# A change to a kernel

A Trainium2 kernel in raw Bass. Each change is traced through the code before it is run; then its result is given, and at the end why.

## The inputs

From the reference program:

~~~python
D_MODEL = 1024
BATCH = 1
SEQ = 1024
DEPTH = 1
CHUNK = 64
Q_BLOCK = 128
PLE_DIM = 256
D_FF = 4 * D_MODEL
EPS = 1e-6
GLA_HEADS = 4
GLA_DK = D_MODEL // 16
GLA_DV = D_MODEL // 8
GLA_GATE_RANK = 16
GLA_TAU = 16.0
GLA_WIDTH = GLA_HEADS * GLA_DV
MLA_HEADS = 8
MLA_NOPE = 64
MLA_ROPE = 32
MLA_V = 64
MLA_QK = MLA_NOPE + MLA_ROPE
MLA_Q_RANK = 256
MLA_KV_RANK = 128
MLA_WIDTH = MLA_HEADS * MLA_V
ROPE_THETA = 10000.0
D_MIX = GLA_WIDTH + MLA_WIDTH
IN_SPLITS = (GLA_HEADS * GLA_DK, GLA_HEADS * GLA_DK, GLA_WIDTH, GLA_GATE_RANK,
             GLA_WIDTH, MLA_Q_RANK, MLA_KV_RANK, MLA_ROPE)
D_IN = (GLA_HEADS * GLA_DK * 2 + GLA_WIDTH * 2 + GLA_GATE_RANK
        + MLA_Q_RANK + MLA_KV_RANK + MLA_ROPE)
POOL_WINDOWS = (2, 4, 8, 16)
N_POOL_GROUPS = len(POOL_WINDOWS)
POOL_WIDTH = D_MODEL // 2
POOL_GC = POOL_WIDTH // N_POOL_GROUPS
HEAD_DIM = 64
N_Q_HEADS = (D_MODEL // 2) // HEAD_DIM
N_KV_HEADS = 2
GROUP = N_Q_HEADS // N_KV_HEADS
WINDOW = 128
BLOCK = 128
def setup_inputs(seed=0):
    out = dict(first_inputs(seed))
    for name, value in second_inputs(seed + 1).items():
        if name != "x":
            out[name + "_2"] = value
    return out
def setup_inputs(seed=0):
    import zlib
    import numpy as np
    out = dict(_drawn_inputs(seed))
    spreads = {}
    factors = {'gla_gate_b': 2.89,
     'mla_q_norm': 6.879,
     'mla_kv_norm': 3.632,
     'qk_norm_q': 6.492,
     'qk_norm_k': 6.408,
     'ple_norm': 14.731,
     'b_ple_gate': 14.937,
     'b_in_2': 4.556,
     'attn_sinks_2': 8.0,
     'gla_gate_w2': 3.274,
     'gla_out_norm': 3.25}
    for name, (base, spread) in spreads.items():
        noise = np.random.default_rng([zlib.crc32(name.encode()), seed]).standard_normal(out[name].shape)
        drawn = base * np.exp(spread * noise) if base else spread * noise
        out[name] = __import__('jax').numpy.asarray(drawn.astype(out[name].dtype))
    for name, factor in factors.items():
        out[name] = (out[name] * factor).astype(out[name].dtype)
    return out
~~~

## The kernel

This version passes the check below. Parts that the changes do not touch are left out, as marked.

~~~python
import math
from contextlib import ExitStack
import concourse.bass as bass
import numpy as np
from concourse import mybir
F32 = mybir.dt.float32
F32R = mybir.dt.float32r
I32 = mybir.dt.int32
ACT = mybir.ActivationFunctionType
ALU = mybir.AluOpType
AX_X = mybir.AxisListType.X
P = 128
S = 1024
D = 1024
DT = D // P
HALF = 512
WIN = S // P
EPS = 1e-6
CHUNK = 64
GH, GDK, GDV, GRANK = 4, 64, 128, 16
# ... lines 21 to 26 stand in the diff
B_PP, B_WIN, B_WOUT, B_MLP1 = 0, 2, 18, 26
B_GATE, B_WIN2, B_MRG, B_WO2, B_MLP2, B_END = 90, 98, 108, 132, 140, 204
O_PP, O_WIN, O_WOUT, O_UP1, O_H1, O_GATE, O_WIN2, O_Y, O_WO2, O_UP2, O_H2 = (
    0, 2, 10, 18, 26, 58, 66, 74, 82, 90, 98)
C_ATTN, C_MLP, C_PLE, C_BPLE, C_MIXPRE, C_MIXPOST, C_MLPPRE, C_MLPPOST = range(0, 64, 8)
C_BIN, C_POOLS, C_GATEB, C_GOUT, C_QN, C_KVN, C_QKQ, C_QKK, C_SINK = 64, 90, 94, 96, 97, 99, 100, 101, 102
NCOL = 110
def build(nc, t):
    ctx = ExitStack()
    with ctx:
        base = (nc.sbuf_base + 31) // 32 * 32
        nc.bump_sbuf(int(207.75 * 1024) + base - nc.sbuf_base)
        def at(name, shape, kb, dt=F32):
            return nc.alloc_sbuf_tensor_at(name, shape, dt, offset=base + int(kb * 1024))
        def sem(name):
            return ctx.enter_context(nc.semaphore(name))
        XB, PB, QB_, WB, TB, RB, CB = 0, 32, 96, 160, 184, 192, 204
        X = at("X", [P, DT, S], XB)
        opP_hi, opP_lo = at("opP_hi", [P, DT, S], PB, F32R), at("opP_lo", [P, DT, S], PB + 32, F32R)
        opQ_hi, opQ_lo = at("opQ_hi", [P, DT, S], QB_, F32R), at("opQ_lo", [P, DT, S], QB_ + 32, F32R)
        w_stage = at("w_stage", [P, 2, 1024], WB)
        w_hi, w_lo = at("w_hi", [P, 2, 1024], WB + 8, F32R), at("w_lo", [P, 2, 1024], WB + 16, F32R)
        T = at("T", [P, 2, S], TB)
# ... lines 50 to 52 left out
        ones = at("ones", [P, P], CB)
        ident = at("ident", [P, P], CB + 0.5)
        col = at("col", [P, NCOL], CB + 1)
        small = at("small", [P, 64], CB + 1.5)
        eps_c, one_c, halfpi_c = small[:, 0:1], small[:, 1:2], small[:, 2:3]
# ... lines 58 to 60 left out
        Z = at("Z", [P, 16, S], QB_)
# ... lines 62 to 72 left out
        SC = at("SC", [P, 2, 2, WIN, P], XB + 16)
        reset = at("reset", [P, S], XB + 16)
# ... lines 75 to 98 stand in the diff
        swk = at("swk", [P, S], QB_ + 48)
        kpad = at("kpad", [P, P + S], QB_ + 52)
# ... lines 101 to 113 left out
        ps = ctx.enter_context(nc.psum_tensor("ps", [P, 8, HALF], F32))
        def banks(a, n):
            return ps[:, a:a + n, :].rearrange("p a b -> p (a b)")
        w_landed = [sem("w_landed0"), sem("w_landed1")]
        w_hi_done, w_lo_done = sem("w_hi_done"), sem("w_lo_done")
        mm_done, evac_done = sem("mm_done"), sem("evac_done")
# ... lines 120 to 126 stand in the diff
        relu_sq = sem("relu_sq")
        pp_back, gated, pp_used, x_upd = sem("pp_back"), sem("gated"), sem("pp_used"), sem("x_upd")
        y_stored = sem("y_stored")
        g = {n: sem("gla_" + n) for n in (
# ... lines 131 to 139 stand in the diff
        fin, x2_spilled = sem("fin"), sem("x2_spilled")
        def bc(ap, shape):
            return ap.to_broadcast(shape)
        class Link:
            def __init__(self, eng, steps):
                self.eng, self.steps, self.n = eng, steps, 0
            def __call__(self, ins):
# ... lines 147 to 152 stand in the diff
                    body(i * 2 + (b0 + j), i + b0 // 2, i * 2 + (n0 + j), j)
        block = ctx.enter_context(nc.Block())
        @block.sync
        def _(sp):
            def load(b, turn, n, slot):
                if not (isinstance(b, int) and b < 2):
                    sp.wait_ge(w_lo_done, b - 1)
                sp.dma_start(w_stage[:, slot, :], t["w_stream"][bass.ds(b * P, P), :]).then_inc(w_landed[slot], 16)
            load(0, 0, 0, 0)
            load(1, 0, 1, 1)
            stream(sp, 2, B_WOUT, load)
# ... lines 164 to 170 stand in the diff
                sp.wait_ge(m["nrm"], h * 2 + 2)
                if not isinstance(h, int) or h >= 1:
                    sp.wait_ge(m["rope"], h)
                sp.dma_start(SW[64:80, :, :], QK[80:96, slot, :, :]).then_inc(m["swap"], 16)
                sp.dma_start(SW[80:96, :, :], QK[64:80, slot, :, :]).then_inc(m["swap"], 16)
# ... lines 176 to 178 left out
            with sp.Fori(0, MH // 2 - 1) as i:
                head_weights(i * 2 + 2, 0)
                swap(i * 2 + 1, 1)
# ... lines 182 to 191 stand in the diff
            pool.dma_start(col[:, :], t["cols"]).then_inc(cst_landed, 16)
            pool.dma_start(ident[:, :], t["ident"]).then_inc(cst_landed, 16)
            pool.dma_start(p_f[:, :, :], t["pT"].rearrange("(k p) n -> p k n", p=P)).then_inc(p_landed, 16)
            for k in range(DT):
                pool.dma_start(X[:, k, :], t["xT"][k * P:(k + 1) * P, :]).then_inc(x_landed[k], 16)
# ... lines 197 to 210 left out
            pool.wait_ge(g["fin"], GH)
            pool.dma_start(wv_m[:, :], t["w_uv"]).then_inc(m["misc"], 16)
# ... lines 213 to 218 stand in the diff
            with pool.Fori(1, DT) as i:
                pool.wait_ge(pp_used, i)
                pool.wait_ge(pp_spilled, 16)
                pool.dma_start(T[:, 1, :], t["pp_spill"][bass.ds(i * P, P), :]).then_inc(pp_back, 16)
            pool.wait_ge(x_upd, DT)
# ... lines 224 to 259 left out
        def _(act):
# ... lines 261 to 272 left out
            def square(src, norm, n, waited=False):
                if not waited:
                    square_free(norm, n)
# ... lines 276 to 283 stand in the diff
            def inverse_root(norm, users_done):
# ... lines 285 to 287 left out
                act.activation(R[:, :], R[:, :], ACT.Exp, scale=-0.5).then_inc(r_done, 1)
# ... lines 289 to 322 left out
            for h in range(GH):
# ... lines 324 to 327 left out
                act.wait_ge(g["nst"], h + 1)
                root = head_root[h]
                link(act.activation(root, banks(2 * h, 2), ACT.Ln, scale=1.0 / GDV, bias=eps_c))
                act.activation(root, root, ACT.Exp, scale=-0.5).then_inc(g["rn"], 1)
# ... lines 332 to 337 stand in the diff
            for a, width in ((0, 256), (1, 128)):
# ... lines 339 to 404 stand in the diff
                act.wait_ge(evac_done, b + 1)
# ... lines 406 to 507 left out
            with act.Fori(0, 4) as i:
                for j in range(2):
                    for q in range(3):
                        o = 3 * j + q
                        next_high(i * 6 + (B_MRG + o), i * 3 + (B_MRG + o) // 2, o % 2)
                        if q < 2:
                            act.wait_ge(evac_done, i * 6 + (B_MRG + o + 1))
                            settle()
                            act.activation(T[:, q, :], T[:, q, :], ACT.Sigmoid,
                                           bias=one(col, i * 2 + (C_BIN + 10 + 8 * q + j))).then_inc(s["sig"], 1)
# ... lines 518 to 547 left out
        def _(v):
            link = Link(v, dve_step)
            def w_low(b, turn, slot):
                v.wait_ge(w_hi_done, b + 1)
                v.tensor_tensor(w_lo[:, slot, :], w_stage[:, slot, :], w_hi[:, slot, :].bitcast(F32), ALU.subtract)\
# ... lines 553 to 560 stand in the diff
                v.wait_ge(operand_hi, n + (count + 1))
                h = tile(hi, n).bitcast(F32)
                if cbase is None:
                    ins = v.tensor_tensor(tile(lo, n), src, h, ALU.subtract)
                else:
                    ins = v.scalar_tensor_tensor(tile(lo, n), src, one(col, n + cbase), h, ALU.mult, ALU.subtract)
                ins.then_inc(operand_ready, 1)
# ... lines 568 to 664 left out
            for h in range(GH):
                o, gr = Z[:, 4 + h, :], Z[:, 12 + h, :]
                v.wait_ge(g["rn"], h + 1)
                link(v.scalar_tensor_tensor(o, o, col[:, C_GOUT:C_GOUT + 1], head_root[h], ALU.mult, ALU.mult))
                v.wait_ge(g["sig"], h + 1)
# ... lines 670 to 675 stand in the diff
                v.wait_ge(m["r"], a + 1)
# ... lines 677 to 680 left out
                v.sem_inc(m["lat"], 1)
            v.wait_ge(m["misc"], 64)
            v.wait_ge(m["stat"], 2)
            rows = slice(64, 96)
# ... lines 685 to 694 left out
            pi32 = float(np.nextafter(np.float32(math.pi), np.float32(0)))
            v.tensor_scalar(ang[rows, :], ang[rows, :], pi32, -pi32, ALU.min, ALU.max).then_inc(m["angle"], 1)
# ... lines 697 to 772 stand in the diff
                add_square(1, n)
# ... lines 774 to 869 left out
                    v.tensor_tensor(z, z, sw, ALU.add).then_inc(s["rope"], 1)
                else:
                    v.wait_ge(s["zero"], 1)
                    v.tensor_tensor(kpad[:, P:P + S], Z2[:, 8, :], swk[:, :], ALU.add).then_inc(s["rope"], 1)
# ... lines 874 to 884 left out
                v.tensor_reduce(m8, S2[:, :, :], AX_X, ALU.max).then_inc(s["sc"], 1)
                v.wait_ge(s["sc"], n * 5 + 2)
                v.tensor_tensor(m8, m8, sink, ALU.max).then_inc(s["sc"], 1)
                v.wait_ge(s["sc"], n * 5 + 3)
                v.tensor_scalar(nm8, m8, -1.0, None, ALU.mult).then_inc(s["sc"], 1)
                v.wait_ge(s["sc"], n * 5 + 4)
                v.tensor_tensor(m8, sink, m8, ALU.subtract).then_inc(s["mx"], 1)
                v.wait_ge(s["exp"], n * 9 + 9)
                v.tensor_tensor(r8, d8, e8, ALU.add).then_inc(s["sc"], 1)
# ... lines 894 to 963 left out
            for k in range(DT):
                link(v.scalar_tensor_tensor(X[:, k, :], X[:, k, :], col[:, C_MLPPOST + k:C_MLPPOST + k + 1], R[:, :],
                                            ALU.mult, ALU.mult))
                v.wait_ge(x_landed[k], 48)
# ... lines 968 to 979 stand in the diff
                                           start=(x == 0 and weight is wh and operand is hi),
                                           stop=(x == len(ks) - 1 and weight is wl))
# ... lines 982 to 992 stand in the diff
                if norm:
# ... lines 994 to 1072 left out
            for h in range(GH):
                pr, r = h // 2, slice(64 * (h % 2), 64 * (h % 2) + 64)
                for w in range(WIN):
                    dst = banks(2 * h, 2)[:, w * P:(w + 1) * P]
# ... lines 1077 to 1090 left out
            for a, src in ((0, SQ[:, 0, :]), (1, SW[:, 0, :])):
                pe.wait_ge(m["sq"], 3)
                for half in range(2):
                    mm = pe.matmul(ps[:, 2 * a + half, :], ones[:, :], src[:, half * HALF:(half + 1) * HALF], start=True, stop=True)
# ... lines 1095 to 1186 stand in the diff
                    for off, hi, lo, ready in ((0, ahi, alo, lambda k: a0 + k + 1),
                                               (8, hhi, hlo, lambda k: gi * 8 + (h0 + k + 1))):
# ... lines 1189 to 1283 left out
    q, k, v, low, r, cq, ckv, kr = np.split(w_in, np.cumsum([256, 256, 512, 16, 512, 256, 128]), axis=1)
    z = np.zeros((D, 48), np.float32)
    misc = np.concatenate([low, z, kr, z[:, :32]], axis=1)
# ... lines 1287 to 1302 left out
    stream = np.concatenate(
        pp + [blocks(np.concatenate([cq, ckv, misc, q, k, v, r], axis=1)), blocks(w_out)]
        + mlp(f["w_mlp_up"][0], f["w_mlp_down"][0]) + [blocks(f["w_ple_gate"][0])]
        + [blocks(np.concatenate([w2[:, :512], q2, w2[:, 1024:1280]], axis=1))] + merge
        + [blocks(f["w_out_2"][0])] + mlp(f["w_up_2"][0], f["w_down_2"][0]), axis=0)
# ... lines 1308 to 1314 left out
    cols = np.concatenate(
        [vec(f[n][0]) for n in ("attn_norm", "mlp_norm", "ple_norm", "b_ple_gate")]
        + [vec(f[n][0]) for n in ("g_mix_pre_2", "g_mix_post_2", "g_mlp_pre_2", "g_mlp_post_2")]
        + [vec(np.concatenate([b2[:512], bq, b2[1024:]])), vec(f["pool_scale_2"][0]), vec(f["gla_gate_b"][0]),
           vec(f["gla_out_norm"][0]), vec(f["mla_q_norm"][0]), vec(f["mla_kv_norm"][0]),
           vec(f["qk_norm_q"][0]), vec(f["qk_norm_k"][0]), np.broadcast_to(f["attn_sinks_2"][0][None], (P, 8))], axis=1)
# ... lines 1321 to 1326 left out
    inv = (10000.0 ** (-np.arange(0, 32, 2, dtype=np.float32) / np.float32(32))).astype(np.float32)
# ... lines 1328 to 1361 left out
~~~

## The check

Each version is built for the chip and then run in the instruction-level simulator with its race detector on. The run must end, and the outputs must be finite and agree with the reference within bounds. A version can fail by a data race, a semaphore race, a deadlock, NaN or inf, wrong values, a read of memory that it has not written, or a refusal by the build. The simulator fills memory that was never written with NaN and refuses most reads of bytes that still belong to an earlier tile.

## Change 1, to the kernel above

~~~diff
--- before.py
+++ after.py
@@ -21,6 +21,9 @@
 NCH = S // CHUNK
 MH, NOPE, ROPE, QKD = 8, 64, 32, 96
 LEVELS = [32, 16, 8, 4, 2, 1]
+PIECES = [(qt, c0, min((qt + 1) * P - c0, HALF)) for qt in range(WIN) for c0 in range(0, (qt + 1) * P, HALF)]
+PIECES_T = [(half, kt, max(half * HALF, kt * P), (half + 1) * HALF - max(half * HALF, kt * P))
+            for half in range(2) for kt in range(4 * half + 4)]
 HD, NQ, NKV = 64, 8, 2
 POOL_W = (2, 4, 8, 16)
 NEG = -1e30
@@ -75,24 +78,23 @@
         decay = small[:, 8:40]
         head_root = [KE[:, 0, :], KE[:, 1, :], E[:, 0, :], E[:, 1, :]]
         head_gate = [Bc[:, 0, :], Bc[:, 1, :], QX[:, 0, :], QX[:, 1, :]]
-        QK = at("QK", [P, 2, 2, S], PB)
-        SQ = at("SQ", [P, 2, S], PB + 16)
-        SW = at("SW", [P, 2, S], PB + 24)
-        RR = at("RR", [P, 2, S], PB + 32)
-        CT, SN = at("CT", [P, S], PB + 40), at("SN", [P, S], PB + 44)
-        PR = at("PR", [P, 2, S], PB + 48)
-        PT = at("PT", [P, 2, S], PB + 56)
-        VM = at("VM", [P, WIN, 512], XB)
-        OT = at("OT", [P, WIN, 512], XB + 16)
+        QK = at("QK", [P, 2, 2, S], XB)
+        SQ = at("SQ", [P, 2, S], XB + 16)
+        SW = at("SW", [P, 2, S], XB + 24)
+        RR = at("RR", [P, 2, S], PB)
+        CT, SN = at("CT", [P, S], PB + 8), at("SN", [P, S], PB + 12)
+        PT = at("PT", [P, 4, HALF], PB + 32)
+        VA = at("VA", [P, 2, WIN, P], PB + 40)
         wq_h = at("wq_h", [P, 2, 192], QB_ + 16)
         wk_h = at("wk_h", [P, 2, 64], QB_ + 17.5)
         wv_m = at("wv_m", [P, 512], QB_ + 18)
         freq = at("freq", [P, 1], QB_ + 20)
         sgn = at("sgn", [P, 1], QB_ + 20.03125)
+        mrow = at("mrow", [P, P], QB_ + 20.5)
         pos_i = at("pos_i", [P, S], QB_ + 24, I32)
-        ang, kf, ki = at("ang", [P, S], PB + 16), at("kf", [P, S], PB + 20), at("ki", [P, S], PB + 24, I32)
-        nmx = small[:, 40:44]
-        den = small[:, 44:48]
+        ang, kf, ki = at("ang", [P, S], XB + 16), at("kf", [P, S], XB + 20), at("ki", [P, S], XB + 24, I32)
+        mx8 = small[:, 40:48]
+        mxb = small[:, 48:52]
         Z2 = at("Z2", [P, 10, S], QB_)
         tabC, tabS = at("tabC", [P, S], QB_ + 40), at("tabS", [P, S], QB_ + 44)
         swq = at("swq", [P, 4, S], QB_)
@@ -120,7 +122,7 @@
         operand_hi, operand_ready = sem("operand_hi"), sem("operand_ready")
         sq_done, ssq_done, stat_done, r_done = sem("sq_done"), sem("ssq_done"), sem("stat_done"), sem("r_done")
         x_landed = [sem(f"x_landed{k}") for k in range(DT)]
-        x_back = [sem(f"x_back{k}") for k in range(DT)]
+        x_back = [sem("x_back0"), sem("x_back1")]
         p_landed, cst_landed, ones_set = sem("p_landed"), sem("cst_landed"), sem("ones_set")
         pp_mm, pp_evac, pp_spilled = sem("pp_mm"), sem("pp_evac"), sem("pp_spilled")
         act_step, dve_step, pool_step = sem("act_step"), sem("dve_step"), sem("pool_step")
@@ -131,9 +133,8 @@
             "consts", "logit", "lin", "soft", "cum", "exps", "kdec", "tr", "trc", "upd", "states",
             "lexp", "lq", "lk", "lmm", "lcp", "out", "oraw", "sq", "nst", "rn", "sig", "fin")}
         m = {n: sem("mla_" + n) for n in (
-            "w0", "w1", "misc", "stat", "r", "lat", "vmm", "vev", "tab", "proj", "pev", "krot", "sq", "nst",
-            "rr", "nrm", "swap", "rope", "qk", "mx", "exp", "tr", "trc", "pv", "ofree", "otr", "otc",
-            "done", "sfree", "inv", "pfree", "prepfree", "angle", "sin")}
+            "w0", "w1", "misc", "consts", "stat", "r", "lat", "tab", "angle", "sin", "job", "jev", "sq", "rr", "nrm",
+            "swap", "swn", "rope", "scores", "corner", "red", "mx", "st", "exp", "pv", "inv", "ofree", "krot")}
         s = {n: sem("swa_" + n) for n in (
             "consts", "z", "pool", "ptmp", "pmm", "y", "vtr", "vtc", "zero", "swap", "rope", "blk", "qk", "sc", "mx",
             "exp", "den", "tra", "tca", "trb", "tcb", "pv", "on", "otr", "otc", "spill", "sig", "mrg", "mt")}
@@ -147,6 +148,8 @@
                 ins.then_inc(self.steps, 1)
                 self.n += 1
                 self.eng.wait_ge(self.steps, self.n)
+        def tile(ap, n):
+            return ap[:, n, :] if isinstance(n, int) else ap[:, bass.ds(n, 1), :].rearrange("p a b -> p (a b)")
         def stream(eng, b0, n, body, n0=0):
             with eng.Fori(0, n // 2) as i:
                 for j in range(2):
@@ -164,7 +167,7 @@
             sp.wait_ge(g["fin"], GH)
             def head_weights(h, slot):
                 if not isinstance(h, int) or h >= 2:
-                    sp.wait_ge(m["proj"], h * 4 - 4)
+                    sp.wait_ge(m["job"], h * 12 - 20)
                 sp.dma_start(wq_h[:, slot, :], t["w_uq"][bass.ds(h * P, P), :]).then_inc(m[f"w{slot}"], 16)
                 sp.dma_start(wk_h[:, slot, :], t["w_uk"][bass.ds(h * P, P), :]).then_inc(m[f"w{slot}"], 16)
             def swap(h, slot):
@@ -182,10 +185,18 @@
                 head_weights(i * 2 + 3, 1)
                 swap(i * 2 + 2, 0)
             swap(MH - 1, 1)
-            sp.wait_ge(m["done"], 4)
-            for k in range(DT):
-                sp.dma_start(X[:, k, :], t["xT"][k * P:(k + 1) * P, :]).then_inc(x_back[k], 16)
-            stream(sp, B_WOUT + 2, B_END - B_WOUT - 2, load)
+            sp.wait_ge(m["st"], 12 * MH + 1)
+            def residual(k, turn, slot):
+                if not isinstance(k, int):
+                    sp.wait_ge(x_back[slot], turn * 16)
+                sp.dma_start(tile(X, k), t["xT"][bass.ds(k * P, P), :]).then_inc(x_back[slot], 16)
+            residual(0, 0, 0)
+            residual(1, 0, 1)
+            with sp.Fori(0, 3) as i:
+                for j in range(2):
+                    load(i * 2 + (B_WOUT + 2 + j), None, None, j)
+                    residual(i * 2 + (2 + j), i + 1, j)
+            stream(sp, B_WOUT + 8, B_END - B_WOUT - 8, load)
         @block.gpsimd
         def _(pool):
             link = Link(pool, pool_step)
@@ -213,6 +224,20 @@
             pool.dma_start(freq[64:96, :], t["freq"]).then_inc(m["misc"], 16)
             pool.dma_start(sgn[64:96, :], t["sgn"]).then_inc(m["misc"], 16)
             pool.dma_start(pos_i[64:96, :], t["positions"].partition_broadcast(ROPE)).then_inc(m["misc"], 16)
+            pool.memset(QK[96:97, :, 1, :], -1.0).then_inc(m["consts"], 1)
+            pool.wait_ge(m["consts"], 1)
+            pool.memset(VA[:, 0, :, 64:128], 1.0).then_inc(m["consts"], 1)
+            pool.wait_ge(m["consts"], 2)
+            pool.memset(VA[:, 1, :, 0:64], 1.0).then_inc(m["consts"], 1)
+            pool.wait_ge(m["consts"], 3)
+            pool.memset(mrow[0:1, 0:64], 0.0).then_inc(m["consts"], 1)
+            pool.wait_ge(m["consts"], 4)
+            pool.memset(mrow[0:1, 64:128], NEG).then_inc(m["consts"], 1)
+            pool.wait_ge(m["tab"], 2)
+            with pool.Fori(0, MH) as h:
+                pool.wait_ge(m["swap"], h * 32 + 32)
+                pool.tensor_tensor(SW[64:96, :, :], SW[64:96, :, :], bc(SN[64:96, :].unsqueeze(1), [ROPE, 2, S]), ALU.mult)\
+                    .then_inc(m["swn"], 1)
             pool.wait_ge(pp_spilled, 16)
             pool.wait_ge(operand_ready, O_H1 + 32)
             pool.dma_start(T[:, 1, :], t["pp_spill"][0:P, :]).then_inc(pp_back, 16)
@@ -276,8 +301,6 @@
                 act.activation(sqs[:, :], src, ACT.Square).then_inc(sq_done, 1)
             def one(ap, n):
                 return ap[:, n:n + 1] if isinstance(n, int) else ap[:, bass.ds(n, 1)]
-            def tile(ap, n):
-                return ap[:, n, :] if isinstance(n, int) else ap[:, bass.ds(n, 1), :].rearrange("p a b -> p (a b)")
             def high(hi, src, cbase, n):
                 settle()
                 act.activation(tile(hi, n), src, ACT.Copy, scale=one(col, n + cbase)).then_inc(operand_hi, 1)
@@ -332,6 +355,8 @@
             for h in range(GH):
                 act.activation(head_gate[h], Z[:, 12 + h, :], ACT.Sigmoid).then_inc(g["sig"], 1)
             act.wait_ge(g["fin"], GH)
+            for k in range(4):
+                act.activation(opP_hi[:, 4 + k, :], Z[:, 12 + k, :], ACT.Copy).then_inc(operand_hi, 1)
             act.activation(SQ[:, 0, :], Z[:, 0, :], ACT.Square).then_inc(m["sq"], 1)
             act.activation(SQ[:, 1, :], Z[:, 1, :], ACT.Square).then_inc(m["sq"], 1)
             act.activation(SW[:, 0, :], Z[:, 2, :], ACT.Square).then_inc(m["sq"], 1)
@@ -339,66 +364,61 @@
                 act.wait_ge(m["stat"], a + 1)
                 link(act.activation(RR[:, a, :], banks(2 * a, 2), ACT.Ln, scale=1.0 / width, bias=eps_c))
                 act.activation(RR[:, a, :], RR[:, a, :], ACT.Exp, scale=-0.5).then_inc(m["r"], 1)
-            for w in range(WIN):
-                act.wait_ge(m["vmm"], w + 1)
-                act.activation(VM[:, w, :], ps[:, 4 + w % 2, :], ACT.Copy).then_inc(m["vev"], 1)
             act.wait_ge(m["angle"], 1)
             act.activation(SN[64:96, :], ang[64:96, :], ACT.Sin).then_inc(m["sin"], 1)
             link(act.activation(CT[64:96, :], ang[64:96, :], ACT.Abs))
             act.activation(CT[64:96, :], CT[64:96, :], ACT.Sin, scale=-1.0, bias=halfpi_c[64:96, :]).then_inc(m["sin"], 1)
-            def prep(h, slot, part):
-                if part < 4:
-                    a, hf = part // 2, part % 2
-                    rows = QKD if a == 0 else NOPE
-                    act.wait_ge(m["proj"], h * 4 + part + 1)
-                    if part == 0:
-                        act.wait_ge(m["prepfree"], h + 1)
-                    act.activation(QK[0:rows, slot, a, hf * HALF:(hf + 1) * HALF], ps[0:rows, 7, :], ACT.Copy)\
-                       .then_inc(m["pev"], 1)
-                    if part == 3:
+            def evacuate(h, slot, j):
+                bank, half = 6 + j % 2, slice(j % 2 * HALF, (j % 2 + 1) * HALF)
+                act.wait_ge(m["job"], h * 12 + (j + 1))
+                if j < 4:
+                    rows = QKD if j < 2 else NOPE
+                    act.activation(QK[0:rows, slot, j // 2, half], ps[0:rows, bank, :], ACT.Copy).then_inc(m["jev"], 1)
+                    if j == 3:
                         act.activation(QK[64:96, slot, 1, :], Z[64:96, 3, :], ACT.Copy).then_inc(m["krot"], 1)
-                        act.wait_ge(m["pev"], h * 8 + 4)
                         act.wait_ge(m["krot"], h + 1)
-                        act.activation(SQ[0:QKD, :, :], QK[0:QKD, slot, :, :], ACT.Square).then_inc(m["sq"], 1)
+                    if j % 2 == 1:
+                        act.wait_ge(m["jev"], h * 12 + (j + 1))
+                        act.activation(SQ[0:QKD, j // 2, :], QK[0:QKD, slot, j // 2, :], ACT.Square).then_inc(m["sq"], 1)
+                elif j < 6:
+                    act.activation(VA[:, slot, 4 * (j - 4):4 * (j - 3), 64 * slot:64 * slot + 64],
+                                   ps[:, bank, 0:256].rearrange("p (a b) -> p a b", a=4), ACT.Copy).then_inc(m["jev"], 1)
                 else:
-                    a, hf = part // 2 - 2, part % 2
-                    dst = RR[0:QKD, a, hf * HALF:(hf + 1) * HALF]
-                    act.wait_ge(m["nst"], h * 4 + part - 3)
-                    if part == 4 and (not isinstance(h, int) or h):
-                        act.wait_ge(m["nrm"], h * 2)
-                    act.activation(dst, ps[0:QKD, 7, :], ACT.Ln, scale=1.0 / QKD, bias=eps_c[0:QKD, :])\
-                       .then_inc(m["pev"], 1)
-                    act.wait_ge(m["pev"], h * 8 + part + 1)
-                    act.activation(dst, dst, ACT.Exp, scale=-0.5).then_inc(m["rr"], 1)
-            def soft(u, qt, slot):
-                width = (qt + 1) * P
-                act.wait_ge(m["mx"], u + 1)
-                act.wait_ge(m["pfree"], u + 1)
-                act.activation(PR[:, slot, 0:width], banks(2 * slot, 2)[:, 0:width], ACT.Exp, scale=1.0 / math.sqrt(QKD),
-                               bias=nmx[:, slot:slot + 1], accum_out=den[:, slot:slot + 1]).then_inc(m["exp"], 1)
+                    a = (j - 6) // 2
+                    act.activation(RR[0:QKD, a, half], ps[0:QKD, bank, :], ACT.Ln, scale=1.0 / QKD, bias=eps_c[0:QKD, :])\
+                       .then_inc(m["jev"], 1)
+                    if j == 9:
+                        act.wait_ge(m["jev"], h * 12 + 10)
+                        act.activation(RR[0:QKD, :, :], RR[0:QKD, :, :], ACT.Exp, scale=-0.5).then_inc(m["rr"], 1)
+            def rows_in(h, slot, more, r):
+                act.wait_ge(m["job"], h * 12 + (12 + (10 if more else 0) + r + 1))
+                act.activation(QK[96:97, slot, 0, r * HALF:(r + 1) * HALF], ps[0:1, 6 + r, :], ACT.Copy).then_inc(m["jev"], 1)
+            def head(h, slot, more):
+                if more:
+                    for j in range(10):
+                        evacuate(h + 1, 1 - slot, j)
+                for r in range(2):
+                    rows_in(h, slot, more, r)
+                for u, (half, kt, q0, width) in enumerate(PIECES_T):
+                    act.wait_ge(m["st"], h * 12 + (u + 2))
+                    act.wait_ge(m["pv"], h * 12 + (u + 1))
+                    act.activation(PT[:, u % 4, 0:width], ps[:, 2 + u % 2, 0:width], ACT.Exp, scale=1.0 / math.sqrt(QKD))\
+                       .then_inc(m["exp"], 1)
             act.wait_ge(m["tab"], 2)
-            act.sem_inc(m["pfree"], 2)
-            act.sem_inc(m["prepfree"], 2)
+            act.wait_ge(m["consts"], 5)
             act.sem_inc(m["exp"], 2)
             act.wait_ge(m["lat"], 3)
-            for part in range(8):
-                prep(0, 0, part)
-            def head_pair(i, last):
-                for j in range(2):
-                    h = i * 2 + j
-                    for qt in range(8):
-                        soft(h * 8 + qt, qt, qt % 2)
-                        if not (last and j == 1):
-                            prep(h + 1, 1 - j, qt)
-            with act.Fori(0, MH // 2 - 1) as i:
-                head_pair(i, False)
-            head_pair(MH // 2 - 1, True)
-            for f in range(4):
-                act.wait_ge(m["otr"], f + 1)
-                act.activation(Z[:, 8 + f, :], banks(2 * (f % 2), 2), ACT.Copy).then_inc(m["otc"], 1)
-            act.wait_ge(m["done"], 4)
-            for k in range(DT):
-                act.wait_ge(m["otc"], min(k + 1, 4))
+            for j in range(10):
+                evacuate(0, 0, j)
+            act.sem_inc(m["jev"], 2)
+            head(0, 0, True)
+            with act.Fori(0, 3) as i:
+                head(i * 2 + 1, 1, True)
+                head(i * 2 + 2, 0, True)
+            head(7, 1, False)
+            act.wait_ge(m["rope"], MH)
+            for k in range(4):
+                act.wait_ge(m["ofree"], 4 * k + 6)
                 act.activation(opP_hi[:, k, :], Z[:, 8 + k, :], ACT.Copy).then_inc(operand_hi, 1)
             def wout_step(b, turn, n, slot):
                 next_high(b, turn, slot)
@@ -553,8 +573,6 @@
                  .then_inc(w_lo_done, 1)
             def next_low(b, turn, slot):
                 w_low(b + 1, turn, 1 - slot)
-            def tile(ap, n):
-                return ap[:, n, :] if isinstance(n, int) else ap[:, bass.ds(n, 1), :].rearrange("p a b -> p (a b)")
             def one(ap, n):
                 return ap[:, n:n + 1] if isinstance(n, int) else ap[:, bass.ds(n, 1)]
             def low(hi, lo, src, count, n, cbase=None):
@@ -670,6 +688,10 @@
                 link(v.tensor_tensor(gr, gr, head_gate[h], ALU.mult))
                 v.tensor_tensor(gr, gr, o, ALU.mult).then_inc(g["fin"], 1)
             v.wait_ge(g["fin"], GH)
+            for k in range(4):
+                v.wait_ge(operand_hi, O_WOUT + k + 1)
+                v.tensor_tensor(opP_lo[:, 4 + k, :], Z[:, 12 + k, :], opP_hi[:, 4 + k, :].bitcast(F32), ALU.subtract)\
+                 .then_inc(operand_ready, 1)
             v.wait_ge(m["sq"], 2)
             v.tensor_tensor(SQ[:, 0, :], SQ[:, 0, :], SQ[:, 1, :], ALU.add).then_inc(m["lat"], 1)
             for a, tiles in ((0, (0, 1)), (1, (2,))):
@@ -697,76 +719,73 @@
             v.wait_ge(m["sin"], 2)
             v.tensor_scalar(SN[rows, :], SN[rows, :], sgn[rows, :], None, ALU.mult).then_inc(m["tab"], 1)
             v.sem_inc(m["tab"], 1)
-            def prep(h, slot, part):
-                if part == 5 or part == 7:
-                    a = part // 2 - 2
-                    v.wait_ge(m["rr"], h * 4 + part - 3)
+            def normalise(h, slot):
+                v.wait_ge(m["rr"], h + 1)
+                for a in range(2):
                     qk = QK[0:QKD, slot, a, :]
                     gain = col[0:QKD, C_QKQ + a:C_QKQ + a + 1]
                     v.scalar_tensor_tensor(qk, qk, gain, RR[0:QKD, a, :], ALU.mult, ALU.mult).then_inc(m["nrm"], 1)
-                if part == 7:
-                    v.wait_ge(m["nrm"], h * 2 + 2)
-                    v.wait_ge(m["swap"], h * 32 + 32)
-                    qk = QK[rows, slot, :, :]
-                    v.tensor_tensor(SW[rows, :, :], SW[rows, :, :], bc(SN[rows, :].unsqueeze(1), [ROPE, 2, S]), ALU.mult)\
-                     .then_inc(m["angle"], 1)
-                    v.tensor_tensor(qk, qk, bc(CT[rows, :].unsqueeze(1), [ROPE, 2, S]), ALU.mult).then_inc(m["angle"], 1)
-                    v.wait_ge(m["angle"], h * 2 + 3)
-                    v.tensor_tensor(qk, qk, SW[rows, :, :], ALU.add).then_inc(m["rope"], 1)
-            def unit_a(h, qt, slot):
-                u, width = h * 8 + qt, (qt + 1) * P
-                sc = banks(2 * slot, 2)
-                v.wait_ge(m["qk"], u + 1)
-                v.memset(sc[0:64, width - 64:width], NEG).then_inc(m["sfree"], 1)
-                v.wait_ge(m["sfree"], u * 3 + 1)
-                v.tensor_reduce(nmx[:, 2 + slot:3 + slot], sc[:, 0:width], AX_X, ALU.max).then_inc(m["sfree"], 1)
-                v.wait_ge(m["sfree"], u * 3 + 2)
-                v.tensor_scalar(nmx[:, slot:slot + 1], nmx[:, 2 + slot:3 + slot], -1.0 / math.sqrt(QKD), None, ALU.mult)\
-                 .then_inc(m["mx"], 1)
-                v.sem_inc(m["sfree"], 1)
-            def unit_b(h, qt, slot):
-                u, width = h * 8 + qt, (qt + 1) * P
-                nb = (width + HALF - 1) // HALF
-                for q in range(nb):
-                    cnt = sum((x + 4) // 4 for x in range(qt)) + q
-                    v.wait_ge(m["tr"], h * 12 + cnt + 1)
-                    w = min(HALF, width - q * HALF)
-                    v.tensor_copy(PT[:, slot, q * HALF:q * HALF + w], ps[:, 4 + q, 0:w]).then_inc(m["trc"], 1)
-                v.wait_ge(m["exp"], u + 3)
-                v.reciprocal(den[:, 2 + slot:3 + slot], den[:, slot:slot + 1]).then_inc(m["inv"], 1)
-            def unit_c(h, qt, slot):
-                u = h * 8 + qt
-                v.wait_ge(m["pv"], u + 1)
-                v.wait_ge(m["inv"], u + 1)
-                v.tensor_scalar(OT[:, qt, bass.ds(h * 64, 64)], ps[:, 6, qt * 64:(qt + 1) * 64], den[:, 2 + slot:3 + slot],
-                                None, ALU.mult).then_inc(m["ofree"], 1)
-            v.sem_inc(m["trc"], 1)
-            v.sem_inc(m["ofree"], 1)
+            def rotate(h, slot):
+                qk = QK[rows, slot, :, :]
+                v.wait_ge(m["nrm"], h * 2 + 2)
+                v.wait_ge(m["swap"], h * 32 + 32)
+                v.tensor_tensor(qk, qk, bc(CT[rows, :].unsqueeze(1), [ROPE, 2, S]), ALU.mult).then_inc(m["angle"], 1)
+                v.wait_ge(m["angle"], h + 2)
+                v.wait_ge(m["swn"], h + 1)
+                v.tensor_tensor(qk, qk, SW[rows, :, :], ALU.add).then_inc(m["rope"], 1)
+            def maximum(h, u):
+                qt, c0, width = PIECES[u]
+                sc = ps[:, u % 2, 0:width]
+                v.wait_ge(m["scores"], h * 12 + (u + 1))
+                if c0 + width == (qt + 1) * P:
+                    v.memset(sc[0:64, width - 64:width], NEG).then_inc(m["corner"], 1)
+                    v.wait_ge(m["corner"], h * 8 + (qt + 1))
+                dst = mx8[:, qt:qt + 1] if c0 == 0 else mxb[:, qt - 4:qt - 3]
+                v.tensor_reduce(dst, sc, AX_X, ALU.max).then_inc(m["red"], 1)
+            def output(h, n, slot, half):
+                o, sums = slice(64 * slot, 64 * slot + 64), slice(64 - 64 * slot, 128 - 64 * slot)
+                v.wait_ge(m["pv"], h * 12 + (8 if half == 0 else 16))
+                v.wait_ge(m["ofree"], h * 2 + (2 + half))
+                v.reciprocal(T[o, half, 0:HALF], ps[sums, 4 + half, :]).then_inc(m["inv"], 1)
+                v.wait_ge(m["inv"], h * 2 + (1 + half))
+                dst = Z[o, 8 + n, half * HALF:(half + 1) * HALF] if isinstance(n, int) else \
+                    Z[o, bass.ds(n + 8, 1), half * HALF:(half + 1) * HALF].rearrange("p a b -> p (a b)")
+                v.tensor_tensor(dst, ps[o, 4 + half, :], T[o, half, 0:HALF], ALU.mult).then_inc(m["ofree"], 1)
+            def head(h, n, n_before, slot, first, more):
+                for u in range(12):
+                    maximum(h, u)
+                    if u == 3:
+                        v.wait_ge(m["red"], h * 12 + 6)
+                        v.sem_inc(m["mx"], 1)
+                    if u == 5 and not first:
+                        output(h - 1, n_before, 1 - slot, 1)
+                v.wait_ge(m["red"], h * 12 + 14)
+                v.tensor_tensor(mx8[:, 4:8], mx8[:, 4:8], mxb, ALU.max).then_inc(m["mx"], 1)
+                if more:
+                    normalise(h + 1, 1 - slot)
+                output(h, n, slot, 0)
+                if more:
+                    rotate(h + 1, 1 - slot)
+            v.sem_inc(m["red"], 2)
+            v.sem_inc(m["ofree"], 2)
             v.wait_ge(m["lat"], 3)
-            for part in range(8):
-                prep(0, 0, part)
-            def head_pair(i, last):
-                for j in range(2):
-                    h = i * 2 + j
-                    for qt in range(8):
-                        unit_a(h, qt, qt % 2)
-                        unit_b(h, qt, qt % 2)
-                        unit_c(h, qt, qt % 2)
-                        if not (last and j == 1):
-                            prep(h + 1, 1 - j, qt)
-            with v.Fori(0, MH // 2 - 1) as i:
-                head_pair(i, False)
-            head_pair(MH // 2 - 1, True)
-            v.wait_ge(m["otr"], 4)
-            v.sem_inc(m["done"], 4)
-            for k in range(DT):
-                low(opP_hi, opP_lo, Z[:, 8 + k, :], O_WOUT - 0, k)
+            normalise(0, 0)
+            rotate(0, 0)
+            head(0, 0, None, 0, True, True)
+            with v.Fori(0, 3) as i:
+                head(i * 2 + 1, i, i, 1, False, True)
+                head(i * 2 + 2, i + 1, i, 0, False, True)
+            head(7, 3, 3, 1, False, False)
+            output(7, 3, 1, 1)
+            for k in range(4):
+                v.wait_ge(operand_hi, O_WOUT + 5 + k)
+                v.tensor_tensor(opP_lo[:, k, :], Z[:, 8 + k, :], opP_hi[:, k, :].bitcast(F32), ALU.subtract)\
+                 .then_inc(operand_ready, 1)
             zero_squares(1)
-            for k in range(DT):
-                v.wait_ge(x_back[k], 16)
             def wout_step(b, turn, n, slot):
                 next_low(b, turn, slot)
                 v.wait_ge(mm_done, b + 1)
+                v.wait_ge(x_back[slot], turn * 16 - (B_WOUT * 8 - 16))
                 v.tensor_tensor(tile(X, n), tile(X, n), banks(2 * slot, 2), ALU.add).then_inc(evac_done, 1)
                 v.wait_ge(evac_done, b + 1)
                 low(opQ_hi, opQ_lo, tile(X, n), O_UP1, n, C_MLP)
@@ -968,12 +987,12 @@
                 v.tensor_tensor(X[:, k, :], X[:, k, :], Xre[:, k, :], ALU.add).then_inc(fin, 1)
         @block.tensor
         def _(pe):
-            def product(psum, wslot, wcols, hi, lo, ks, ready=None):
+            def product(psum, wslot, wcols, hi, lo, ks, ready=None, by_tile=False):
                 for x, k in enumerate(ks):
                     if ready is not None:
                         pe.wait_ge(operand_ready, ready(k))
-                    wh = w_hi[:, wslot, wcols(x)]
-                    wl = w_lo[:, wslot, wcols(x)]
+                    wh = w_hi[:, wslot, wcols(k if by_tile else x)]
+                    wl = w_lo[:, wslot, wcols(k if by_tile else x)]
                     for weight, operand in ((wh, hi), (wh, lo), (wl, hi)):
                         for half in range(2):
                             mm = pe.matmul(ps[:, psum + half, :], weight, operand[:, k, half * HALF:(half + 1) * HALF],
@@ -982,11 +1001,11 @@
                 return mm
             def wcols(x):
                 return slice(x * P, (x + 1) * P)
-            def dense(hi, lo, ready):
+            def dense(hi, lo, ready, ks=range(DT)):
                 def body(b, turn, n, slot):
                     pe.wait_ge(w_lo_done, b + 1)
                     pe.wait_ge(evac_done, b - 1)
-                    product(2 * slot, slot, wcols, hi, lo, range(DT), ready).then_inc(mm_done, 1)
+                    product(2 * slot, slot, wcols, hi, lo, ks, ready, True).then_inc(mm_done, 1)
                 return body
             def statistic(norm):
                 pe.wait_ge(ssq_done, 9 * norm + 9)
@@ -1095,92 +1114,93 @@
                 mm.then_inc(m["stat"], 1)
             pe.wait_ge(m["lat"], 3)
             pe.wait_ge(m["misc"], 64)
-            for w in range(WIN):
-                if w >= 2:
-                    pe.wait_ge(m["vev"], w - 1)
-                pe.matmul(ps[:, 4 + w % 2, :], Z[:, 2, w * P:(w + 1) * P], wv_m[:, :], start=True, stop=True).then_inc(m["vmm"], 1)
-            def prep(h, slot, part):
-                if isinstance(h, int) and h == 0 and part == 0:
-                    pass
+            pe.wait_ge(m["consts"], 5)
+            pe.wait_ge(m["r"], 2)
+            def job(g):
+                if not isinstance(g, int) or g >= 2:
+                    pe.wait_ge(m["jev"], g - 1)
+            def make(h, slot, j):
+                bank, cols = 6 + j % 2, slice(j % 2 * HALF, (j % 2 + 1) * HALF)
+                job(h * 12 + j)
+                if j == 0:
+                    pe.wait_ge(m[f"w{slot}"], (h - slot) * 16 + 32)
+                    if not isinstance(h, int) or h >= 1:
+                        pe.wait_ge(m["st"], h * 12 - 11)
+                        pe.wait_ge(m["pv"], h * 12 - 8)
+                if j < 2:
+                    for k in range(2):
+                        mm = pe.matmul(ps[0:QKD, bank, :], wq_h[:, slot, k * QKD:(k + 1) * QKD], Z[:, k, cols],
+                                       start=(k == 0), stop=(k == 1))
+                elif j < 4:
+                    mm = pe.matmul(ps[0:NOPE, bank, :], wk_h[:, slot, :], Z[:, 2, cols], start=True, stop=True)
+                elif j < 6:
+                    for x in range(4):
+                        w = 4 * (j - 4) + x
+                        mm = pe.matmul(ps[:, bank, x * 64:(x + 1) * 64], Z[:, 2, w * P:(w + 1) * P],
+                                       wv_m[:, bass.ds(h * 64, 64)], start=True, stop=True)
                 else:
-                    pe.wait_ge(m["pev"], h * 8 + part)
-                if part < 4:
-                    a, hf = part // 2, part % 2
-                    cols = slice(hf * HALF, (hf + 1) * HALF)
-                    if part == 0:
-                        pe.wait_ge(m[f"w{slot}"], (h - slot) * 16 + 32)
-                    if a == 0:
-                        for k in range(2):
-                            mm = pe.matmul(ps[0:QKD, 7, :], wq_h[:, slot, k * QKD:(k + 1) * QKD], Z[:, k, cols],
-                                           start=(k == 0), stop=(k == 1))
-                    else:
-                        mm = pe.matmul(ps[0:NOPE, 7, :], wk_h[:, slot, :], Z[:, 2, cols], start=True, stop=True)
-                    mm.then_inc(m["proj"], 1)
-                else:
-                    a, hf = part // 2 - 2, part % 2
-                    pe.wait_ge(m["sq"], h + 4)
-                    pe.matmul(ps[0:QKD, 7, :], ones[0:QKD, 0:QKD], SQ[0:QKD, a, hf * HALF:(hf + 1) * HALF],
-                              start=True, stop=True).then_inc(m["nst"], 1)
-            def qk(h, hslot, qt, slot):
-                u, width = h * 8 + qt, (qt + 1) * P
-                pe.wait_ge(m["rope"], h + 1)
-                pe.wait_ge(m["exp"], u + 1)
-                for a in range(0, width, HALF):
-                    n = min(HALF, width - a)
-                    mm = pe.matmul(banks(2 * slot, 2)[:, a:a + n], QK[0:QKD, hslot, 0, qt * P:(qt + 1) * P],
-                                   QK[0:QKD, hslot, 1, a:a + n], start=True, stop=True)
-                mm.then_inc(m["qk"], 1)
-                if qt == 7:
-                    pe.wait_ge(m["qk"], u + 1)
-                    pe.sem_inc(m["prepfree"], 1)
-            def tr(h, qt, slot):
-                u, width = h * 8 + qt, (qt + 1) * P
-                pe.wait_ge(m["exp"], u + 3)
-                before = sum((x + 4) // 4 for x in range(qt))
-                for q in range((width + HALF - 1) // HALF):
-                    cnt = before + q
-                    pe.wait_ge(m["trc"], h * 12 + (before + 1))
-                    for kt in range(4 * q, min(4 * q + 4, qt + 1)):
-                        mm = pe.transpose(ps[:, 4 + q, (kt - 4 * q) * P:(kt - 4 * q + 1) * P], PR[:, slot, kt * P:(kt + 1) * P],
-                                          ident[:, :])
-                    mm.then_inc(m["tr"], 1)
-                pe.wait_ge(m["tr"], h * 12 + before + (width + HALF - 1) // HALF)
-                pe.sem_inc(m["pfree"], 1)
-            def pv(h, qt, slot):
-                u, width = h * 8 + qt, (qt + 1) * P
-                before = sum((x + 4) // 4 for x in range(qt)) + (width + HALF - 1) // HALF
-                pe.wait_ge(m["trc"], h * 12 + (before + 1))
-                pe.wait_ge(m["ofree"], u + 1)
-                for kt in range(qt + 1):
-                    mm = pe.matmul(ps[:, 6, qt * 64:(qt + 1) * 64], PT[:, slot, kt * P:(kt + 1) * P],
-                                   VM[:, kt, bass.ds(h * 64, 64)], start=(kt == 0), stop=(kt == qt))
-                mm.then_inc(m["pv"], 1)
-            pe.wait_ge(m["vev"], WIN)
-            for part in range(8):
-                prep(0, 0, part)
-            def head_pair(i, last):
-                for j in range(2):
-                    h = i * 2 + j
-                    qk(h, j, 0, 0)
-                    for qt in range(8):
-                        if qt < 7:
-                            qk(h, j, qt + 1, (qt + 1) % 2)
-                        if not (last and j == 1):
-                            prep(h + 1, 1 - j, qt)
-                        tr(h, qt, qt % 2)
-                        pv(h, qt, qt % 2)
-            with pe.Fori(0, MH // 2 - 1) as i:
-                head_pair(i, False)
-            head_pair(MH // 2 - 1, True)
-            pe.wait_ge(m["ofree"], 8 * MH + 1)
-            for f in range(4):
-                if f >= 2:
-                    pe.wait_ge(m["otc"], f - 1)
-                for w in range(WIN):
-                    mm = pe.transpose(banks(2 * (f % 2), 2)[:, w * P:(w + 1) * P], OT[:, w, f * P:(f + 1) * P], ident[:, :])
-                mm.then_inc(m["otr"], 1)
-            pe.wait_ge(m["otc"], 4)
-            stream(pe, B_WOUT, 8, dense(opP_hi, opP_lo, lambda k: O_WOUT + k + 1))
+                    a = (j - 6) // 2
+                    pe.wait_ge(m["sq"], h * 2 + (4 + a))
+                    mm = pe.matmul(ps[0:QKD, bank, :], ones[0:QKD, 0:QKD], SQ[0:QKD, a, cols], start=True, stop=True)
+                mm.then_inc(m["job"], 1)
+            def scores_of(h, slot, u):
+                qt, c0, width = PIECES[u]
+                if u == 0:
+                    pe.wait_ge(m["rope"], h + 1)
+                pe.wait_ge(m["red"], h * 12 + (u + 1))
+                pe.matmul(ps[:, u % 2, 0:width], QK[0:QKD, slot, 0, qt * P:(qt + 1) * P],
+                          QK[0:QKD, slot, 1, c0:c0 + width], start=True, stop=True).then_inc(m["scores"], 1)
+            def maxima(h, more, r):
+                g = h * 12 + (12 + (10 if more else 0) + r)
+                job(g)
+                pe.wait_ge(m["mx"], h * 2 + (r + 1))
+                for x in range(4):
+                    mm = pe.transpose(ps[0:1, 6 + r, x * P:(x + 1) * P], mx8[:, 4 * r + x:4 * r + x + 1], ident[:, :])
+                mm.then_inc(m["job"], 1)
+            def scores_t(h, slot, more, u):
+                half, kt, q0, width = PIECES_T[u]
+                if kt == 0:
+                    pe.wait_ge(m["jev"], h * 12 + (12 + (10 if more else 0) + half + 1))
+                pe.wait_ge(m["exp"], h * 12 + (u + 1))
+                diagonal = q0 == kt * P
+                mm = pe.matmul(ps[:, 2 + u % 2, 0:width], QK[0:QKD + 1, slot, 1, kt * P:(kt + 1) * P],
+                               QK[0:QKD + 1, slot, 0, q0:q0 + width], start=True, stop=not diagonal)
+                if diagonal:
+                    mm = pe.matmul(ps[:, 2 + u % 2, 0:64], mrow[0:1, :], ones[0:1, 0:64], start=False, stop=True)
+                mm.then_inc(m["st"], 1)
+            def values(h, slot, u):
+                half, kt, q0, width = PIECES_T[u]
+                if kt == 0:
+                    pe.wait_ge(m["ofree"], h * 2 + (1 + half))
+                pe.wait_ge(m["exp"], h * 12 + (u + 3))
+                c0 = q0 - half * HALF
+                pe.matmul(ps[:, 4 + half, c0:c0 + width], VA[:, slot, kt, :], PT[:, u % 4, 0:width],
+                          start=(kt == 0), stop=(kt == 4 * half + 3)).then_inc(m["pv"], 1)
+            def head(h, slot, more):
+                for u in range(12):
+                    scores_of(h, slot, u)
+                    if more and u < 10:
+                        make(h + 1, 1 - slot, u)
+                for r in range(2):
+                    maxima(h, more, r)
+                scores_t(h, slot, more, 0)
+                scores_t(h, slot, more, 1)
+                for u in range(12):
+                    if u + 2 < 12:
+                        scores_t(h, slot, more, u + 2)
+                    values(h, slot, u)
+            pe.sem_inc(m["st"], 1)
+            pe.sem_inc(m["pv"], 4)
+            for j in range(10):
+                make(0, 0, j)
+            pe.sem_inc(m["job"], 2)
+            head(0, 0, True)
+            with pe.Fori(0, 3) as i:
+                head(i * 2 + 1, 1, True)
+                head(i * 2 + 2, 0, True)
+            head(7, 1, False)
+            pe.wait_ge(m["exp"], 12 * MH + 2)
+            stream(pe, B_WOUT, 8, dense(opP_hi, opP_lo, lambda k: O_WOUT + (k + 4) % 8 + 1, (4, 5, 6, 7, 0, 1, 2, 3)))
             def mlp(b0, norm, ahi, alo, a0, hhi, hlo, h0):
                 statistic(norm)
                 with pe.Fori(0, 4) as gi:
~~~

### Trace

1. The diff, hunk by hunk.
   - `PIECES` and `PIECES_T` each hold 12 pieces per head.
   - Buffers: QK, SQ, SW, ang, kf and ki move to XB. RR, CT, SN, PT and VA are in PB, and mrow is at QB_+20.5. mx8 and mxb are small[40:52].
   - Semaphores: x_back shrinks to two and m is renamed (job, jev, scores, st, red, swn and others). `tile` is hoisted.
   - sync: the weight wait becomes `h * 12 - 20`, and the residual is loaded in slots.
   - gpsimd: five memsets and a loop that multiplies SW.
   - ACT: early opP_hi[4..7], `evacuate`, `rows_in`, exps on banks 2/3.
   - DVE: early opP_lo[4..7], `maximum`, `output`, residual waits.
   - PE: `make` (banks 6/7), `scores_of` (0/1), `maxima` (6/7), `scores_t` (2/3), `values` (4/5), and a rotated ks order in `dense`.

2. Do the buffers overlap while live?
   - PB: RR is 0-8, CT 8-12, SN 12-16, opP_hi[4..7] 16-32, PT 32-40, VA 40-48 and opP_lo[4..7] 48-64. These are disjoint.
   - XB: QK 0-16, SQ 16-24, SW 24-32.
   - QB_: mrow is 20.5-21, after sgn and before pos_i at 24.
   - ang shares SQ and ki shares SW. ACT reads ang before its squares, and DVE is past ki before `normalise`.
   - The late opP_hi[0..3] overwrite RR, CT and SN only after `act.wait_ge(m["rope"], MH)`. The late opP_lo[0..3] overwrite PT and VA after `output(7, 3, 1, 1)`, which waits for pv 7*12+16=100=4+96.
   - Closed.

3. Scores and maxima. The pieces are qt0..3 at u0..3, then two for each of qt4..7.
   - PE waits for red h*12+u+1. With the seed of 2, that is reduce u-2, which used the same bank. For u=0 the wait is 1. For h=3, u=5 it is 42, which is reduce 39 of those after the seed.
   - The corner pieces are u=0,1,2,3,5,7,9,11, eight per head, and match `h * 8 + (qt + 1)`.
   - `v.wait_ge(m["red"], h * 12 + 6)` before the mx increment means four reduces are done. +14 means all twelve.
   - The next head's reduces overwrite mx8 only after PE passed jev for both rows. Closed.

4. Is the mask right in transposed form? The old memset hides keys 64..127 of the diagonal block from queries 0..63. mrow has NEG in columns 64..127 and multiplies ones[0:1, 0:64], so it adds NEG to key partitions 64..127 and query columns 0..63. A diagonal piece starts at q0 == kt*P, for half 0 kt0..3 and half 1 kt4..7. Row 96 gives -1 times the maximum. Its K side comes from Pool (consts 5) and its Q side from `rows_in`. The values are finite and right.

5. `scores_t` and `values`.
   - scores_t waits for exp h*12+u+1. With the seed of 2, that is exp u-2. ACT waits for st h*12+u+2, and the seed is 1. ACT's pv h*12+u+1 with the seed of 4 frees PT slot u%4. values waits for exp h*12+u+3.
   - kt=0 covers all 512 columns with start. Later, narrower pieces accumulate where the bits are set, as the Trainium skill's page on PSUM states for matmuls without first_mm.
   - values waits for ofree 2h+1+half, which is the previous head's output of the same bank.
   - output(h-1, 1) is at u=5 of DVE's head h, before PE needs it, so no cycle forms. For head 7, pv 92 and 100 are reached. Closed.

6. Reuse of QK, VA, RR and the weights.
   - `make` for h at j=0 waits for st 12h-11 and pv 12h-8, which is all of head h-2. For h=1 the seeds 1 and 4 meet these.
   - RR: make(h+1) runs after scores_of(h,0) saw rope h+1, so normalise(h) is over.
   - head_weights(2) waits for job 4, and head_weights(3) for 16. Those are the fourth jobs of heads 0 and 1.
   - SW: swap h waits for rope h, Pool waits for swap 32h+32, and DVE waits for swn h+1. Closed.

7. Job numbering. make(h, j) is job h*12+j. maxima of head h are h*12+22+r, and for head 7, 96+r. Head 0 has ten makes and no maxima before it, so `pe.sem_inc(m["job"], 2)` and `act.sem_inc(m["jev"], 2)` fill numbers 10 and 11. Is each fill ordered after the increments it follows?
   - ACT: evacuate(0,0,9) contains `act.wait_ge(m["jev"], h * 12 + 10)`, so jev is 10 before the fill. Closed.
   - PE: the last lines of make(0,0,9) are the matmul with `mm.then_inc(m["job"], 1)`. The next statement is `pe.sem_inc(m["job"], 2)`, with no wait for job 10.

8. The PE side by hand. Before matmul 8, job(8) needs jev 7. Before matmul 9, job(9) waits for jev >= 8, so jobs 0..7 are complete and evacuated and job is at least 8. Matmul 8 may still run when matmul 9 is dispatched. The Trainium skill's page on PSUM says that a sequencer-only semaphore operation waits only for earlier instructions to be dispatched, not completed. The +2 can therefore land at job=8 and make it 10. ACT's evacuate(0,0,8) waits for 9 and evacuate(0,0,9) waits for 10. Either can pass while the matmul into bank 6 or 7 is in flight.

   Does some other line guard it? evacuate(0,0,8) has only `act.wait_ge(m["job"], h * 12 + (j + 1))` before its Ln, and so does evacuate(0,0,9). Nothing else ties ACT to matmul 8 or 9. The removed code put `pe.wait_ge(m["tr"], ...)` or `pe.wait_ge(m["qk"], u + 1)` in front of its pfree and prepfree increments. Here that wait is missing. This is a fault in the semaphore itself: the wait for 10 can be met by either the matmul's increment or the fill.

9. Are the other seeds of the same kind? red, ofree, st, pv and exp are seeded before the first counted instruction, so no in-flight increment can be mistaken. mx mixes `v.sem_inc` with a tensor_tensor increment, but the wait for the next head's scores comes between them. Closed.

10. The tail.
   - residual(2+j, i+1, j) waits for 16 at i=0.
   - DVE waits `turn * 16 - (B_WOUT * 8 - 16)`. With turn 9 that is 144-128=16, with turn 12 it is 64.
   - sync waits for st 97, which is all of head 7, before it overwrites QK.
   - ready for k=4 is O_WOUT+1 and for k=0 it is O_WOUT+5. These match the order of the operand_ready increments, and `by_tile` picks weight columns by k.
   - The final opP_hi[k] waits for ofree 4k+6, both heads of the tile. Closed.

11. Weighing. Buffers, counts, mask and loops close. The one open fault is the unguarded job fill after head 0's tenth job. It is met early, and a detector that follows which increments can meet a wait should name the semaphore before any data mismatch. If the simulator retires the fill strictly after the matmul and does not flag it, the kernel would pass. The printed lines do not settle that. The forecast is a semaphore race on mla_job.

Verdict before the run: it fails with a semaphore race (chance of passing: 37 in 100).

### Result

The version failed with a semaphore race.

~~~text
SemaphoreRace: Activation (I-701) waits for semaphore $170 mla_job >= 9, which can be met by PE (I-5054) (incremented it to 9) and also by PE (I-5058) (incremented it to 12): on hardware the wait may pass after either.
~~~

## Trying a fix

Step 8 found it: I-5054, raising `mla_job` to 9, fits the matmul of `make(0, 0, 8)`, and I-5058, raising it to 12, fits `pe.sem_inc(m["job"], 2)`. The fill needs a wait for 10 in front, mirroring what `evacuate(0, 0, 9)` does for `jev`.

~~~diff
--- before.py
+++ after.py
@@ -1194,4 +1194,5 @@
             for j in range(10):
                 make(0, 0, j)
+            pe.wait_ge(m["job"], 10)
             pe.sem_inc(m["job"], 2)
             head(0, 0, True)
~~~

The wait orders the fill after all ten job increments, so the ACT waits for 9 and 10 can be met only by their own matmuls. Matmul 9 already waits for jev 8 and then completes unaided, so no cycle forms and the numbering stays at 12. The other printed seeds precede their counts or follow a wait. The remaining risk is a hidden buffer race or wrong value later in the heads or the tail, partly in left-out lines. Chance of passing: 84 in 100.

The patched version passed the check.

The passing run confirms that the wait before the fill removes the race; the patched version was not run on a chip. It cures the fault and gives up no printed overlap, since the first scores wait for rope 1, which already needs job 10. One phrase is too wide, "precede their counts or follow a wait": `v.sem_inc(m["tab"], 1)` comes after the tensor_scalar that also raises tab, with no wait for that increment in between, but every printed wait on tab is for 2, which needs both increments.

## Why change 1 failed

An increment that a wait did not count and that is large enough to stand in for one it counted is safe only when it is ordered after that wait or after the increments that the wait counted; the fill was ordered after neither. The Trainium skill's PSUM page supplies the rest: a semaphore increment that only the sequencer handles waits for dispatch, not completion. Before the change, every printed increment of `m["proj"]` came from a matmul, so no fill could stand in for one.

A chip could therefore let ACT read bank 6 or 7 while the matmul writes it. That gives a collision error or wrong values (not run).

The trace in hindsight. The forecast was right, and by the real cause. Step 8 decided it, and it also covers the wait for 10, which the message does not name.

Step 7 rightly closed the jev fill by `act.wait_ge(m["jev"], h * 12 + 10)`.

The result settles step 11's doubt whether the checker flags this fill: it does. The trace named no second fault, and none showed in the patched run, as far as the check reaches.

To carry over. When a bare `sem_inc` skips numbers on a semaphore that engine instructions also increment on completion, check each wait that does not count it: a `sem_inc` large enough to stand in for an increment that the wait counted must be ordered after that wait or after the increments that the wait counted. A wait on the issuing engine for the last earlier count, as in the patch, is one way to get the second. Test it with every value possible at that point, from the lowest guaranteed up, plus the fill against every pending wait.
